# A change to a kernel

A Trainium2 kernel in raw Bass. Each change is traced through the code before it is run; then its result is given, and at the end why.

## The inputs

From the reference program:

~~~python
D_MODEL = 1024
BATCH = 1
SEQ = 128
DEPTH = 1
DEC_BATCH = 1
DEC_SEQ = 1024
PAST_LEN = 128
GRID_W = 64
N_HEADS = 16
HEAD_DIM = 64
D_RWKV = N_HEADS * HEAD_DIM
D_CONV = D_MODEL
CONV_W = 3
D_DECAY_LORA = 64
D_AAA_LORA = 64
D_GATE_LORA = 128
D_FF = 4 * D_MODEL
N_BRANCH = 2
D_IN_PROJ = 3 * D_RWKV + 2 * D_DECAY_LORA + 2 * D_AAA_LORA + D_GATE_LORA + 3 * D_CONV + N_BRANCH * D_MODEL
EPS = 1e-6
LNX_EPS = 64e-5
kernel_name = 'bidir_rwkv7_shortconv_flow_step'
_drawn_inputs = setup_inputs
def setup_inputs(seed: int = 0) -> dict:
    key = jax.random.key(seed)
    ks = jax.random.split(key, 32)
    def nrm(i, shape, scale):
        return scale * jax.random.normal(ks[i], shape, dtype=jnp.float32)
    st_shape = (DEC_BATCH, DEPTH, N_HEADS, HEAD_DIM, HEAD_DIM)
    return {
        'x_prompt': nrm(0, (BATCH, SEQ, D_MODEL), 1.0),
        'x_sample': nrm(1, (DEC_BATCH, DEC_SEQ, D_MODEL), 1.0),
        'state_rwkv_fwd': nrm(2, st_shape, 0.5),
        'state_rwkv_bwd': nrm(3, st_shape, 0.5),
        'c': nrm(4, (DEC_BATCH, D_MODEL), 1.0),
        'c_ctx': nrm(5, (D_MODEL,), 1.0),
        'norm1_g': 1.0 + nrm(6, (DEPTH, D_MODEL), 0.05),
        'norm2_g': 1.0 + nrm(7, (DEPTH, D_MODEL), 0.05),
        'w_ada': nrm(8, (DEPTH, D_MODEL, 6 * D_MODEL), 0.5 * D_MODEL ** -0.5),
        'b_ada': nrm(9, (DEPTH, 6 * D_MODEL), 0.02),
        'w_in': nrm(10, (DEPTH, D_MODEL, D_IN_PROJ), D_MODEL ** -0.5),
        'w0': -1.0 + nrm(11, (DEPTH, 2, D_RWKV), 0.3),
        'w2': nrm(12, (DEPTH, 2, D_DECAY_LORA, D_RWKV), 0.1),
        'a0': nrm(13, (DEPTH, 2, D_RWKV), 0.1),
        'a2': nrm(14, (DEPTH, 2, D_AAA_LORA, D_RWKV), 0.5 * D_AAA_LORA ** -0.5),
        'g2': nrm(15, (DEPTH, D_GATE_LORA, D_RWKV), D_GATE_LORA ** -0.5),
        'k_k': 0.85 + nrm(16, (DEPTH, D_RWKV), 0.05),
        'k_a': 1.0 + nrm(17, (DEPTH, D_RWKV), 0.05),
        'r_k': nrm(18, (DEPTH, N_HEADS, HEAD_DIM), 0.1),
        'lnx_w': 1.0 + nrm(19, (DEPTH, D_RWKV), 0.05),
        'lnx_b': nrm(20, (DEPTH, D_RWKV), 0.02),
        'conv_w': nrm(21, (DEPTH, CONV_W, D_CONV), CONV_W ** -0.5),
        'w_pa': nrm(22, (DEPTH, D_RWKV, D_MODEL), D_RWKV ** -0.5),
        'w_pb': nrm(23, (DEPTH, D_CONV, D_MODEL), D_CONV ** -0.5),
        'w_o': nrm(24, (DEPTH, D_MODEL, D_MODEL), D_MODEL ** -0.5),
        'w_ff1': nrm(25, (DEPTH, D_MODEL, D_FF), D_MODEL ** -0.5),
        'w_ff2': nrm(26, (DEPTH, D_FF, D_MODEL), D_FF ** -0.5),
        'final_norm_g': 1.0 + nrm(27, (D_MODEL,), 0.05),
    }
def setup_inputs(seed=0):
    import zlib
    import numpy as np
    out = dict(_drawn_inputs(seed))
    spreads = {}
    factors = {'state_rwkv_fwd': 8.0,
     'state_rwkv_bwd': 8.0,
     'k_k': 22.925,
     'lnx_w': 8.0,
     'lnx_b': 42.744,
     'norm2_g': 3.048}
    for name, (base, spread) in spreads.items():
        noise = np.random.default_rng([zlib.crc32(name.encode()), seed]).standard_normal(out[name].shape)
        drawn = base * np.exp(spread * noise) if base else spread * noise
        out[name] = __import__('jax').numpy.asarray(drawn.astype(out[name].dtype))
    for name, factor in factors.items():
        out[name] = (out[name] * factor).astype(out[name].dtype)
    return out
~~~

## The kernel

This version passes the check below. Parts that the changes do not touch are left out, as marked.

~~~python
from contextlib import ExitStack
import concourse.bass as bass
from concourse import mybir
F32 = mybir.dt.float32
BF16 = mybir.dt.bfloat16
F32R = mybir.dt.float32r
ALU = mybir.AluOpType
ACT = mybir.ActivationFunctionType
P = 128
D = 1024
KT = D // P
LAT, CTX = 1024, 128
T = LAT + CTX
G = 3
GN = T // G
C = 128
NC_LAT = LAT // C
NC = T // C
PAIRS = 8
HD = 64
ROW = 64
# ... lines 22 to 28 stand in the diff
EPS = 1e-6
LNX_EPS = 64e-5
DECAY = 0.6065306597126334
N_ADA_FIRST = 16
N_PRO = N_ADA_FIRST + 3
PAIR_BLOCKS = 12
N_PAIR0 = N_PRO
# ... lines 36 to 39 left out
N_SPLIT = N_BLOCKS - N_WO0
PK_W2, PK_A2, PK_ST, PK_VEC = 0, 256, 512, 640
V_W0, V_A0, V_KK, V_KA, V_RK, V_CONV, N_VEC = 0, 2, 4, 5, 6, 7, 10
# ... lines 43 to 55 stand in the diff
        self.eng = dict(groups)
        per = {e: G * sum(1 for _, x in TURN if x == e) for e in "AD"}
        first = {e: G * sum(1 for _, x in FIRST if x == e) for e in "AD"}
        self.full0 = (G * len(FIRST) if turns else 0) + G * len(TURN) * i
        self.ev0 = {e: (first[e] if turns else 0) + per[e] * i for e in "AD"}
    def full(self, name, cg):
        return self.full0 + (G * self.groups.index(name) + cg + 1)
    def emptied(self, name, cg=G - 1):
        e = self.eng[name]
        before = self.groups[:self.groups.index(name)]
        return e, self.ev0[e] + (G * sum(1 for n in before if self.eng[n] == e) + cg + 1)
# ... lines 67 to 76 stand in the diff
    def __init__(self, eng, sem):
        self.eng, self.sem, self.n, self.base, self.per = eng, sem, 0, 0, 0
    def step(self, ins):
        ins.then_inc(self.sem, 1)
        self.n += 1
    def settle(self):
        self.eng.wait_ge(self.sem, self.base + self.n)
# ... lines 84 to 90 left out
def flow_step(nc, xs, xp, wblocks, pack, packl, vecs, csil_in, consts, gfin, y_out, yp_out, st_out):
    ctx = ExitStack()
    with ctx:
        def sem(name):
            return ctx.enter_context(nc.semaphore(name))
# ... lines 96 to 98 left out
        banks = [ctx.enter_context(nc.psum_tensor(f"bank{i}", [P, 512], F32)) for i in range(8)]
        def sb(st, name, shape, dt=F32):
            return st.enter_context(nc.sbuf_tensor(name, shape, dt))
        ring = [sb(ctx, f"ring{s}", [P, KT, P]) for s in range(RING)]
        ident = sb(ctx, "ident", [P, P])
        bones = sb(ctx, "bones", [P, P])
        ones = sb(ctx, "ones", [P, P])
        mods = sb(ctx, "mods", [P, 48, 2])
        csil = sb(ctx, "csil", [P, KT, 2])
# ... lines 108 to 114 left out
        xn = sb(pair_st, "xn", [P, KT, T])
# ... lines 116 to 132 left out
        pk = sb(pw, "pk", [P, PK])
        pl = sb(pw, "pl", [P, PL])
        half = sb(pw, "half", [P, 6])
        rt, kt, kk, kds, yf = (sb(pw, n, [P, T]) for n in ("rt", "kt", "kk", "kds", "yf"))
        yb = kk
        vp = sb(pw, "vp", [P, NC, 2, P])
        vn = sb(pw, "vn", [P, NC, P])
        ar = [sb(pw, f"ar{d}", [P, NC, 2, C]) for d in range(2)]
        bk = [sb(pw, f"bk{d}", [P, NC, 2, C]) for d in range(2)]
        mid, emid, gstep = ([sb(pw, f"{n}{d}", [P, NC]) for d in range(2)] for n in ("mid", "emid", "gstep"))
        sfin = sb(pw, "sfin", [P, 2, HD])
        cct, cv = (sb(pw, n, [P, T]) for n in ("cct", "cv"))
        urp = [sb(pw, f"urp{d}", [P, 2, P]) for d in range(2)]
        up = urp
        state = [[sb(pw, f"state{d}{q}", [P, P]) for q in range(2)] for d in range(2)]
# ... lines 148 to 150 left out
        thw = [sb(tmpst, f"thw{d}", [P, T]) for d in range(2)]
        tha = [sb(tmpst, f"tha{d}", [P, T]) for d in range(2)]
        cum, en, tmp, gat = (sb(tmpst, n, [P, T]) for n in ("cum", "en", "tmp", "gat"))
# ... lines 154 to 185 left out
        squares = mix_raw[:, :, :].rearrange("p k t -> p (k t)")
        fss = sb(fin, "fss", [P, NC, 2])
# ... lines 188 to 194 stand in the diff
            fin_full fin_sq fin_sum fin_std fin_free fin_out gf_in""".split()
        S = {n: ctx.enter_context(nc.semaphore(n)) for n in names}
        w_full = [ctx.enter_context(nc.semaphore(f"w_full{s}")) for s in range(RING)]
        ev = {e: ctx.enter_context(nc.semaphore(f"emptied_by_{e}")) for e in "AD"}
# ... lines 199 to 206 left out
        def cols(cg):
            return slice(cg * GN, (cg + 1) * GN)
# ... lines 209 to 214 left out
        def _(sp):
            def load(b, slot):
                sp.dma_start(ring[slot][:], wblocks[b]).then_inc(w_full[slot], 16)
# ... lines 218 to 226 left out
            sp.dma_start(cst[:], consts[:, K_OFF:]).then_inc(S["mask_in"], 16)
            for b in range(RING, N_PRO + RING):
                if b - RING < N_ADA_FIRST:
                    sp.wait_ge(S["ada1_full"], b - RING + 1)
                else:
                    sp.wait_ge(S["pro_full"], 2 * G * KT + G * (b - RING - N_ADA_FIRST + 1))
                load(b, b % RING)
            def turn(tu, p, behind):
                if behind is not None:
                    sp.wait_ge(S["s0_ok"], 2 * p)
                sp.dma_start(pk[:], pack[p]).then_inc(S["pk_in"], 16)
# ... lines 238 to 259 stand in the diff
                    sp.dma_start(st_out[d, p], sfin[:, d, :]).then_inc(S["sf_out"], 16)
            def spill_branch(tu, p):
                sp.wait_ge(ev["D"], tu.emptied("g2")[1])
                sp.dma_start(xa_d[p], yf[:]).then_inc(S["xa_out"], 16)
# ... lines 264 to 267 left out
            sp.wait_ge(ev["D"], last.ev0["D"])
            sp.dma_start(pl[:], packl[PAIRS - 1]).then_inc(S["pl_in"], 16)
# ... lines 270 to 280 left out
        def _(pool):
# ... lines 282 to 348 left out
            for i in range(NC):
                pool.wait_ge(S["fin_free"], 2 * i + 2)
                dst = y_out[i * P:(i + 1) * P, :] if i < NC_LAT else yp_out
# ... lines 352 to 354 left out
        def _(pe):
            def mm(out, lhsT, rhs, start, stop):
                return nc.tensor.matmul(out, lhsT, rhs, start=start, stop=stop)
            def weights(b, it=0, per=0):
                pe.wait_ge(w_full[b % RING], it * (16 * per // RING) + 16 * (b // RING + 1))
                return ring[b % RING]
# ... lines 361 to 388 left out
            for b in range(3):
                w = weights(N_ADA_FIRST + b)
                for cg in range(G):
# ... lines 392 to 394 left out
                    for k in range(KT):
                        ins = mm(banks[n % WAVE][:, :GN], w[:, k, :], xn[:, k, cols(cg)], k == 0, k == KT - 1)
# ... lines 397 to 469 stand in the diff
                        if next(filler, "end") == "end":
                            return
# ... lines 472 to 504 left out
                def gram(j, h, d):
                    c = chunk(d, j)
                    n = 4 * NC * p + (4 * j + 2 * h + d)
                    if h or d:
                        pe.wait_ge(S["gram_ok"], n)
                    elif j:
                        pe.wait_ge(S["tok_ok"], NC * p + j)
                    pe.wait_ge(S["pad_ok"], n + 1)
                    rhs = ar[d][:, c, :, :].rearrange("p a t -> p (a t)")
                    mm(banks[3][:, 0:2 * P], bkp[d][h][:, 0:C], rhs, True, True)
                    mm(banks[3][:, 2 * P:4 * P], bkp[d][h][:, C:2 * C], rhs, True, True).then_inc(S["gram_full"], 1)
                def token_major(j):
                    pe.wait_ge(S["gram_ok"], 4 * NC * p + (4 * j + 4))
                    for d in range(2):
                        for x in range(2):
                            ins = nc.tensor.transpose(banks[3][:, (2 * d + x) * P:(2 * d + x + 1) * P], bk[d][:, chunk(d, j), x, :], ident[:])
                    ins.then_inc(S["tok_full"], 1)
                def invert(j, lev, h, part):
# ... lines 523 to 530 left out
                    elif part == "left":
                        pe.wait_ge(S["tc_ok"], n)
                        mm(o, ltc[q][h][:], tc[h][:], True, True).then_inc(S["p1_full"], 1)
                    else:
                        pe.wait_ge(S["p1_ok"], n)
                        pe.wait_ge(S["xtb_ok"], n)
                        mm(o, p1[h][:], xtb[h][:], True, True).then_inc(S["dt_full"], 1)
                for h in range(2):
                    for d in range(2):
                        gram(0, h, d)
                token_major(0)
                for j in range(NC):
# ... lines 543 to 549 stand in the diff
                            gram(j + 1, 1, 0)
                        for h in range(2):
                            invert(j, lev, h, "left")
# ... lines 553 to 577 stand in the diff
            first = Turn(FIRST, False)
            for _ in first_projections(first, 0):
                pass
# ... lines 581 to 642 left out
        def _(act):
            A = nc.scalar.activation
# ... lines 645 to 653 left out
            for c in range(KT):
                if c >= 2:
                    act.wait_ge(S[f"xt_out{c % 2}"], 16 * (c // 2))
                for cg in range(G):
                    n = G * c + cg
                    act.wait_ge(S["pro_full"], n + 1)
                    A(xt_s[:, c % 2, cols(cg)], banks[n % WAVE][:, :GN], ACT.Copy).then_inc(S["pro_act"], 1)
            for b, (dst, f, sc) in enumerate(((wl, ACT.Tanh, 1.0), (al, ACT.Copy, 1.0), (gl, ACT.Tanh, 0.5))):
                for cg in range(G):
                    n = G * (2 * KT + b) + cg
                    act.wait_ge(S["pro_full"], n + 1)
                    A(dst[:, cols(cg)], banks[n % WAVE][:, :GN], f, scale=sc).then_inc(S["pro_act"], 1)
            def empty(tu, name, out, func, **kw):
                for cg in range(G):
                    act.wait_ge(S["pj_full"], tu.full(name, cg))
                    A(out(cg), banks[cg][:, :GN], func, **kw).then_inc(ev["A"], 1)
# ... lines 670 to 702 stand in the diff
                act.wait_ge(S["exp_ok"], 8 * it + (4 * d + 1))
                A(cum[:], cum[:], ACT.Exp).then_inc(S["exp_ok"], 1)
                A(thw[d][:], thw[d][:], ACT.Exp).then_inc(S["exp_ok"], 1)
                A(emid[d][:], mid[d][:], ACT.Exp).then_inc(S["exp_ok"], 1)
            def scan(p, tu):
                def at(j, d):
                    return 2 * NC * p + (2 * j + d + 1)
                def pads(j):
                    for h in range(2):
                        hs = slice(h * HD, (h + 1) * HD)
# ... lines 713 to 719 left out
                def outputs(j, d):
# ... lines 721 to 724 left out
                    A((yf, yb)[d][:, c * C:(c + 1) * C], banks[6 + d][:, 3 * P:4 * P], ACT.Copy).then_inc(S["y_ok"], 1)
# ... lines 726 to 731 left out
                        else:
                            outputs(j, d)
# ... lines 734 to 744 stand in the diff
                tokens(0)
                for j in range(NC):
                    if j + 1 < NC:
                        pads(j + 1)
                    for lev in range(3):
# ... lines 750 to 765 stand in the diff
                act.wait_ge(S["s0_ok"], 2 * i + 2)
                scan(i, tu)
                prepare(tu, i + 1, i)
            act.wait_ge(S["s0_ok"], 2 * PAIRS)
            scan(PAIRS - 1, None)
            prepare(Turn(LAST, True, PAIRS - 1), None, PAIRS - 1)
            def high(b, it=0, per=0, before=0):
                slot = (N_WO0 + b) % RING
                act.wait_ge(w_full[slot], it * (16 * per // RING) + 16 * ((N_WO0 + b) // RING + 1))
# ... lines 775 to 793 left out
            for m in range(KT):
                act.wait_ge(S["xs_ok"], m + 1)
                for a, b, kind in ((0, LAT, 0), (LAT, T, 1)):
                    ins = A(xn2_raw[:, m, a:b], xn2_raw[:, m, a:b], ACT.Identity,
                            scale=mul2[:, m, kind:kind + 1], bias=mods[:, 24 + m, kind:kind + 1])
# ... lines 799 to 823 left out
        def _(dve):
            V = nc.vector
            ch = Chain(dve, S["dve_chain"])
            mul, add, sub = ALU.mult, ALU.add, ALU.subtract
            stt = V.scalar_tensor_tensor
# ... lines 829 to 867 left out
            V.tensor_scalar(gl[:], gl[:], 0.5, 0.5, mul, add).then_inc(S["lora_ok"], 1)
            dve.wait_ge(S["zero_ok"], 1)
            ch.settle()
            def par(i):
                return pk[:, PK_VEC + i:PK_VEC + i + 1]
            def full(tu, name, cg):
                dve.wait_ge(S["pj_full"], tu.full(name, cg))
            def filled(tu, name):
                e, n = tu.emptied(name)
                dve.wait_ge(ev[e], n)
# ... lines 878 to 886 stand in the diff
                        o, x = o[:, ::-1], x[:, ::-1]
                    ch.step(V.tensor_tensor_scan(o, ones[:], x, 0.0, mul, add))
                ch.settle()
                end = C - 1 if d == 0 else 0
                ch.step(V.tensor_scalar(mid[d][:], a3(cum[:])[:, :, end:end + 1].rearrange("p c t -> p (c t)"), 0.5, None, mul))
                ch.settle()
                ch.step(V.tensor_tensor(a3(cum[:]), a3(cum[:]), bc(mid[d][:], C), sub))
# ... lines 894 to 908 stand in the diff
                ch.step(V.tensor_tensor(ar[d][:, :, 0, :], a3(kk[:]), a3(thw[d][:]), mul))
                dve.wait_ge(S["exp_ok"], 8 * it + (4 * d + 4))
# ... lines 911 to 957 stand in the diff
                    ch.settle()
# ... lines 959 to 1002 stand in the diff
                        return
                    dve.wait_ge(S["sy_full"], 2 * NC * p + (2 * j + d + 1))
                    o = banks[6 + d]
                    if j < NC_LAT:
# ... lines 1007 to 1009 left out
                        stt(new[:], new[:], gstep[d][:, c:c + 1], bones[:], mul, mul).then_inc(S["s_ok"], 1)
                    else:
                        for h in range(2):
                            hs = slice(h * HD, (h + 1) * HD)
# ... lines 1014 to 1017 left out
                def gram(j, h, d):
                    dve.wait_ge(S["gram_full"], 4 * NC * p + (4 * j + 2 * h + d + 1))
                    V.tensor_tensor(gmat[j % 2][d][h][:].rearrange("p (x a) t -> p x (a t)", x=2),
                                    banks[3][:, :].rearrange("p (x a) -> p x a", x=2),
                                    gmask[:, d:d + 1, :].to_broadcast([P, 2, 2 * P]), mul).then_inc(S["gram_ok"], 1)
# ... lines 1023 to 1025 left out
                for j in range(NC):
                    q = j % 2
                    for lev in range(LEVELS):
                        at = NL * NC * p + (NL * j + 2 * lev + 1)
                        for h in range(2):
                            dve.wait_ge(S["tr_full"], at + h)
                            V.tensor_tensor(tc[h][:], banks[4 + h][:, 0:P], trim[:, lev, :], mul).then_inc(S["tc_ok"], 1)
                        if lev in (3, 4) and j + 1 < NC:
                            gram(j + 1, lev - 3, 0)
                        for h in range(2):
                            dve.wait_ge(S["p1_full"], at + h)
                            V.tensor_tensor(p1[h][:], banks[4 + h][:, 0:P], offm[:, lev, :], mul).then_inc(S["p1_ok"], 1)
                        if j and lev == 2:
                            for d in range(2):
                                states(j - 1, d)
                        if lev in (3, 4) and j + 1 < NC:
                            gram(j + 1, lev - 3, 1)
# ... lines 1043 to 1057 stand in the diff
            ch.step(V.tensor_tensor(mul2[:], mul2[:], bc(vec[:, 56:64], 2), mul))
            V.tensor_scalar(hgt1[:], mods[:, 16:24, :], 0.5, None, mul).then_inc(S["o_free"], WAVE)
            dve.wait_ge(S["o_free"], WAVE)
            ch.settle()
            def mix_low(it, s, cg):
                dve.wait_ge(S["hi_ok"], 2 * G * it + (G * s + cg + 1))
                m = 2 * it + s
                V.tensor_tensor(mix_lo[:, m, cols(cg)], mix_raw[:, m, cols(cg)], mix_hi[:, m, cols(cg)].bitcast(F32), sub).then_inc(S["mix_ok"], 1)
# ... lines 1066 to 1153 left out
    for lev in range(LEVELS):
# ... lines 1155 to 1166 left out
def kernel(x_prompt, x_sample, state_rwkv_fwd, state_rwkv_bwd, c, c_ctx, norm1_g, norm2_g, w_ada, b_ada, w_in,
# ... lines 1168 to 1171 left out
    def col(w, n):
        return w[:, n * P:(n + 1) * P].reshape(KT, P, P).transpose(1, 0, 2).reshape(P, KT * P)
    wi, wada = np.asarray(w_in)[0], np.asarray(w_ada)[0]
    r1, r2, ro = np.asarray(w_pa)[0], np.asarray(w_pb)[0], np.asarray(w_o)[0]
# ... lines 1176 to 1183 stand in the diff
    for e in range(FFE):
        blocks += [col(f1, e * HB + m) for m in range(HB)]
# ... lines 1186 to 1213 left out
    ins = [nc.dram_tensor(n, a.shape, mybir.dt.from_np(a.dtype), kind="ExternalInput").ap() for n, a in arrays.items()]
# ... lines 1215 to 1220 left out
~~~

## The check

Each version is built for the chip and then run in the instruction-level simulator with its race detector on. The run must end, and the outputs must be finite and agree with the reference within bounds. A version can fail by a data race, a semaphore race, a deadlock, NaN or inf, wrong values, a read of memory that it has not written, or a refusal by the build. The simulator fills memory that was never written with NaN and refuses most reads of bytes that still belong to an earlier tile.

## Change 1, to the kernel above

~~~diff
--- before.py
+++ after.py
@@ -22,7 +22,7 @@
 FFE = 8
 HB = 4
 WAVE = 6
-CH_PAIR = 71
+CH_PAIR = 62
 POOL_PAIR = 36
 RING = 4
 LEVELS = 6
@@ -43,13 +43,14 @@
 PK = PK_VEC + N_VEC
 PL_G2, PL_W, PL_B, PL = 0, 128, 129, 130
 K_ID, K_BO, K_ONE, K_OFF, K_TRI, K_M1, K_GM, K_ALL = [P * n for n in (0, 1, 2, 3, 9, 15, 16, 20)]
-TURN = [("r", "A"), ("k", "A"), ("v", "A"), ("w0", "A"), ("a0", "A"), ("w1", "A"), ("a1", "A"), ("ks", "D"),
-        ("bon", "A"), ("vt", "D"), ("za", "A"), ("mu", "D"), ("zb", "A"), ("var", "A"), ("g2", "D"),
-        ("cc", "A"), ("ch", "D"), ("cb", "D")]
+FILL = [("r", "A"), ("k", "A"), ("v", "A"), ("cc", "A"), ("ch", "D"), ("cb", "D")]
+TURN = FILL + [("ks", "A"), ("bon", "A"), ("w0", "A"), ("a0", "A"), ("w1", "A"), ("a1", "A"), ("vt", "D"),
+               ("za", "A"), ("mu", "D"), ("zb", "A"), ("var", "A"), ("g2", "D")]
 BEHIND = ("bon", "vt", "mu", "var", "g2")
 FIRST = [g for g in TURN if g[0] not in BEHIND]
 LAST = [g for g in TURN if g[0] in BEHIND]
-STREAM = ["r", "k", "v", "za", "zb", "cc", "ch", "cb"]
+STREAM = ["r", "k", "v", "cc", "ch", "cb", "za", 0, 1, "zb", 2, 3]
+PIECE = 8
 class Turn:
     def __init__(self, groups, turns, i=0):
         self.groups = [n for n, _ in groups]
@@ -67,10 +68,10 @@
     def freed(self, name, cg):
         i = self.groups.index(name)
         if i:
-            return self.emptied(self.groups[i - 1], cg)
+            return [self.emptied(self.groups[i - 1], cg)]
         if isinstance(self.full0, int) and self.full0 == 0:
-            return None
-        return "D", self.ev0["D"] + (cg + 1 - G)
+            return []
+        return [(e, self.ev0[e] + (cg + 1 - G)) for e in "AD"]
 def chunk(d, j):
     return j if d == 0 or j == NC_LAT else NC_LAT - 1 - j
 class Chain:
@@ -188,7 +189,7 @@
         frs = sb(fin, "frs", [P, NC])
         fin.close()
         names = """x_in cst_in mask_in pro_full pro_act pro_dve xt_out0 xt_out1 cst_ok ss_ok rs_a1 xnrm_ok csil_a csil_ok ada1_full
-            zero_ok lora_ok pk_in pl_in pj_full half_ok ada_full ada_ok kksq_ok nrms_ok lw_ok exp_ok prod_ok yc_ok vp_ok
+            zero_ok lora_ok pk_in pl_in pj_full half_ok ada_full ada_ok kksq_ok logw_ok kf_ok kd_ok lw_ok exp_ok prod_ok yc_ok vp_ok
             ysq_ok s0_ok gram_full gram_ok tok_full tok_ok pad_ok xt0_ok xtb_ok tr_full tc_ok p1_full p1_ok dt_full xt_ok tri_ok
             ur_full ur_ok u_full u_ok sy_full s_ok y_ok sf_ok xb_out xa_out ga_out sf_out act_chain dve_chain
             pool_chain ab_in gt_in xt_in0 xt_in1 wh_ok wl_ok o_full o_free raw_ok hi_ok mix_ok sq_ok acc_ok sum_full rs_a2 xs_ok raw2_ok n2hi_ok n2_ok hsq_ok hhi_ok h_ok
@@ -238,22 +239,21 @@
                 if behind is not None:
                     sp.wait_ge(ev["D"], tu.ev0["D"])
                     sp.dma_start(pl[:], packl[behind]).then_inc(S["pl_in"], 16)
-                for k in range(RING, PAIR_BLOCKS + RING):
-                    name = STREAM[k - RING] if k - RING < len(STREAM) else None
-                    if name:
+                for k, name in enumerate(STREAM):
+                    if isinstance(name, str):
                         sp.wait_ge(S["pj_full"], tu.full(name, G - 1))
                     else:
-                        sp.wait_ge(S["ada_full"], 4 * p + (k - RING - len(STREAM) + 1))
-                    load(PAIR_BLOCKS * p + (N_PAIR0 + k), (N_PAIR0 + k) % RING)
+                        sp.wait_ge(S["ada_full"], 4 * p + name + 1)
+                    load(PAIR_BLOCKS * p + (N_PAIR0 + RING + k), (N_PAIR0 + k) % RING)
                     if name in ("za", "zb", "cb"):
                         e, n = tu.emptied(name)
                         dst, src, out = {"za": (ga_d, gat, "ga_out"), "zb": (gb_d, gat, "ga_out"), "cb": (xb_d, cv, "xb_out")}[name]
                         sp.wait_ge(ev[e], n)
                         sp.dma_start(dst[p], src[:]).then_inc(S[out], 16)
-                    if name == "v" and behind is not None:
+                    if name == "cb" and behind is not None:
                         spill_states(behind)
-                    if name == "zb" and behind is not None:
-                        spill_branch(tu, behind)
+                if behind is not None:
+                    spill_branch(tu, behind)
             def spill_states(p):
                 sp.wait_ge(S["sf_ok"], 4 * p + 4)
                 for d in range(2):
@@ -397,73 +397,74 @@
                     ins.then_inc(S["pro_full"], 1)
             pe.wait_ge(S["pro_act"], G * (KT + 3))
             pe.wait_ge(S["lora_ok"], 1)
-            def fills(tu, name, nb, it):
+            def fills(tu, name, it):
                 w = None
                 for cg in range(G):
-                    n = 0
-                    for i in range(G if name == "v" else 1):
-                        for k in range(KT):
-                            if n == 0:
-                                if cg == 0:
-                                    w = weights(N_PAIR0 + nb, it, PAIR_BLOCKS)
-                                free = tu.freed(name, cg)
-                                if free:
-                                    pe.wait_ge(ev[free[0]], free[1])
-                            n += 1
-                            if name == "v":
+                    for n in range(PIECE):
+                        if n == 0:
+                            if cg == 0:
+                                w = weights(N_PAIR0 + STREAM.index(name), it, PAIR_BLOCKS)
+                            for e, count in tu.freed(name, cg):
+                                pe.wait_ge(ev[e], count)
+                        if name == "v":
+                            for x in range(G * n, G * n + G):
+                                i, k = x // KT, x % KT
                                 t = cg * G + i
                                 ins = mm(banks[cg][:, i * P:(i + 1) * P], xn[:, k, t * P:(t + 1) * P], w[:, k, :], k == 0, k == KT - 1)
-                            else:
-                                ins = mm(banks[cg][:, :GN], w[:, k, :], xn[:, k, cols(cg)], k == 0, k == KT - 1)
-                            if k == KT - 1 and i == (G if name == "v" else 1) - 1:
-                                ins.then_inc(S["pj_full"], 1)
-                            yield
+                        else:
+                            ins = mm(banks[cg][:, :GN], w[:, n, :], xn[:, n, cols(cg)], n == 0, n == KT - 1)
+                        if n == PIECE - 1:
+                            ins.then_inc(S["pj_full"], 1)
+                        yield
             def project(tu, name, it):
-                for _ in fills(tu, name, STREAM.index(name), it):
+                for _ in fills(tu, name, it):
                     pass
+            def modulation(it, b):
+                w = weights(N_PAIR0 + STREAM.index(b), it, PAIR_BLOCKS)
+                for k in range(KT):
+                    ins = mm(banks[7][:, 2 * b:2 * b + 2], w[:, k, :], csil[:, k, :], k == 0, k == KT - 1)
+                ins.then_inc(S["ada_full"], 1)
             def single(tu, name, lhsT, rhs):
                 for cg in range(G):
-                    e, n = tu.freed(name, cg)
-                    pe.wait_ge(ev[e], n)
+                    for e, n in tu.freed(name, cg):
+                        pe.wait_ge(ev[e], n)
                     mm(banks[cg][:, :GN], lhsT, rhs[:, cols(cg)], True, True).then_inc(S["pj_full"], 1)
             def prepare(tu, it, behind):
+                if it is not None:
+                    pe.wait_ge(S["kksq_ok"], it + 1)
+                    single(tu, "ks", bones[:], tmp)
+                if behind is not None:
+                    pe.wait_ge(S["prod_ok"], behind + 1)
+                    single(tu, "bon", bones[:], kds)
                 if it is not None:
                     pe.wait_ge(S["pk_in"], 16 * it + 16)
                     for d in range(2):
                         single(tu, f"w{d}", pk[:, PK_W2 + d * P:PK_W2 + (d + 1) * P], wl)
                         single(tu, f"a{d}", pk[:, PK_A2 + d * P:PK_A2 + (d + 1) * P], al)
-                    pe.wait_ge(S["kksq_ok"], it + 1)
-                    single(tu, "ks", bones[:], tmp)
-                if behind is not None:
-                    pe.wait_ge(S["prod_ok"], behind + 1)
-                    single(tu, "bon", bones[:], kds)
+                if behind is not None:
                     for cg in range(G):
-                        e, n = tu.freed("vt", cg)
-                        pe.wait_ge(ev[e], n)
+                        for e, n in tu.freed("vt", cg):
+                            pe.wait_ge(ev[e], n)
                         for i in range(G):
                             for h in range(2):
                                 ins = mm(banks[cg][:, i * P:(i + 1) * P], vp[:, cg * G + i, h, :], ident[:], h == 0, h == 1)
                         ins.then_inc(S["pj_full"], 1)
                 if it is not None:
                     project(tu, "za", it)
+                    modulation(it, 0)
+                    modulation(it, 1)
                 if behind is not None:
                     pe.wait_ge(S["yc_ok"], behind + 1)
                     single(tu, "mu", bones[:], yf)
                 if it is not None:
                     project(tu, "zb", it)
+                    modulation(it, 2)
+                    modulation(it, 3)
                 if behind is not None:
                     pe.wait_ge(S["ysq_ok"], behind + 1)
                     single(tu, "var", bones[:], cct)
                     pe.wait_ge(S["pl_in"], 16 * behind + 16)
                     single(tu, "g2", pl[:, PL_G2:PL_G2 + P], gl)
-                if it is not None:
-                    for name in ("cc", "ch", "cb"):
-                        project(tu, name, it)
-                    for b in range(4):
-                        w = weights(N_PAIR0 + 8 + b, it, PAIR_BLOCKS)
-                        for k in range(KT):
-                            ins = mm(banks[7][:, 2 * b:2 * b + 2], w[:, k, :], csil[:, k, :], k == 0, k == KT - 1)
-                        ins.then_inc(S["ada_full"], 1)
             def scan(p, filler):
                 def fill(n):
                     for _ in range(n):
@@ -543,7 +544,7 @@
                     for lev in range(LEVELS):
                         for h in range(2):
                             invert(j, lev, h, "turn")
-                        fill(3 if lev == LEVELS - 1 else 2)
+                        fill(1)
                         if lev == 3 and j + 1 < NC:
                             gram(j + 1, 0, 0)
                         if lev == 4 and j + 1 < NC:
@@ -553,25 +554,31 @@
                         if j and lev < 3:
                             for d in range(2):
                                 (serial_ur, serial_u, serial_sy)[lev](j - 1, d)
-                        if lev == 3 and j + 1 < NC:
-                            gram(j + 1, 0, 1)
-                        if lev == 4 and j + 1 < NC:
-                            gram(j + 1, 1, 1)
-                        if lev == 5 and j + 1 < NC:
-                            token_major(j + 1)
+                        if j + 1 < NC:
+                            if lev in (1, 3, 4, 5):
+                                fill(1)
+                            if lev == 3:
+                                gram(j + 1, 0, 1)
+                            if lev == 4:
+                                gram(j + 1, 1, 1)
+                            if lev == 5:
+                                token_major(j + 1)
                         for h in range(2):
                             invert(j, lev, h, "right")
+                        fill(1)
                 for stage in (serial_ur, serial_u, serial_sy):
                     for d in range(2):
                         if stage is serial_ur:
                             pe.wait_ge(S["tok_ok"], NC * p + NC)
                         stage(NC - 1, d)
-                fill(PAIRS * 100)
+                    fill(2)
+                for _ in filler:
+                    pass
             def none():
                 return iter(())
             def first_projections(tu, it):
-                for name in ("r", "k", "v"):
-                    yield from fills(tu, name, STREAM.index(name), it)
+                for name, _ in FILL:
+                    yield from fills(tu, name, it)
             def begin(p):
                 pe.wait_ge(S["s0_ok"], 2 * p + 2)
                 pe.wait_ge(S["vp_ok"], p + 1)
@@ -670,33 +677,44 @@
             def prepare(tu, it, behind):
                 if it is not None:
                     act.wait_ge(S["half_ok"], it + 1)
+                    A(tmp[:], kt[:], ACT.Square, scale=pk[:, PK_VEC + V_KK:PK_VEC + V_KK + 1]).then_inc(S["kksq_ok"], 1)
+                    empty(tu, "ks", lambda cg: en[:, cols(cg)], ACT.Sqrt)
+                if behind is not None:
+                    empty(tu, "bon", lambda cg: cct[:, cols(cg)], ACT.Copy)
+                if it is not None:
                     for d in range(2):
                         empty(tu, f"w{d}", lambda cg: thw[d][:, cols(cg)], ACT.Tanh, scale=0.5, bias=half[:, d:d + 1])
+                        act.wait_ge(ev["A"], tu.emptied(f"w{d}")[1])
+                        A(thw[d][:], thw[d][:], ACT.Copy, scale=-0.5 * DECAY, bias=-0.5 * DECAY).then_inc(S["logw_ok"], 1)
                         empty(tu, f"a{d}", lambda cg: tha[d][:, cols(cg)], ACT.Tanh, scale=0.5, bias=half[:, 2 + d:3 + d])
-                    act.wait_ge(ev["D"], tu.emptied("ks")[1])
-                    A(en[:], en[:], ACT.Sqrt).then_inc(S["nrms_ok"], 1)
-                if behind is not None:
-                    empty(tu, "bon", lambda cg: cct[:, cols(cg)], ACT.Copy)
-                if it is not None:
+                        if d == 0:
+                            act.wait_ge(S["pj_full"], tu.full("ks", G - 1))
+                            k_factor(tu, 0)
                     decays(it, 0)
+                    act.wait_ge(S["kd_ok"], 2 * it + 1)
+                    k_factor(tu, 1)
                     if behind is not None:
                         act.wait_ge(S["pj_full"], tu.full("vt", G - 1))
                     for h in range(2):
                         hs = slice(h * HD, (h + 1) * HD)
                         ins = A(vp[:, :, h, hs], vn[:, :, hs], ACT.Copy)
                     ins.then_inc(S["vp_ok"], 1)
+                    if behind is not None:
+                        act.wait_ge(S["ga_out"], 32 * it)
                     empty(tu, "za", lambda cg: gat[:, cols(cg)], ACT.Tanh, scale=0.5)
+                    decays(it, 1)
+                if behind is not None:
+                    act.wait_ge(ev["D"], tu.emptied("mu")[1])
+                    A(cct[:], yf[:], ACT.Square).then_inc(S["ysq_ok"], 1)
+                if it is not None:
                     act.wait_ge(S["ga_out"], 32 * it + 16)
-                    decays(it, 1)
                     empty(tu, "zb", lambda cg: gat[:, cols(cg)], ACT.Tanh, scale=0.5)
                 if behind is not None:
                     empty(tu, "var", lambda cg: cct[:, cols(cg)], ACT.Sqrt, scale=1.0 / HD, bias=eps_t[:, 1:2])
-                if it is not None:
-                    if behind is not None:
-                        act.wait_ge(ev["D"], tu.emptied("g2")[1])
-                    empty(tu, "cc", lambda cg: cct[:, cols(cg)], ACT.Copy)
-                if behind is not None:
                     act.wait_ge(S["xa_out"], 16 * behind + 16)
+            def k_factor(tu, d):
+                act.wait_ge(ev["A"], tu.emptied(f"a{d}")[1])
+                A(tmp[:], tha[d][:], ACT.Identity, scale=half[:, 4:5], bias=half[:, 5:6]).then_inc(S["kf_ok"], 1)
             def decays(it, d):
                 act.wait_ge(S["lw_ok"], 2 * it + d + 1)
                 A(en[:], cum[:], ACT.Exp, scale=-1.0).then_inc(S["exp_ok"], 1)
@@ -734,11 +752,11 @@
                 def tokens(j):
                     act.wait_ge(S["tok_full"], NC * p + j + 1)
                     A(tok[j % 2][:].rearrange("p d x c -> p (d x c)"), banks[3][:, :], ACT.Copy).then_inc(S["tok_ok"], 1)
-                def projected(j):
-                    if tu is None:
+                def projected(n):
+                    name, cg = FILL[n // G][0], n % G
+                    if tu is None or FILL[n // G][1] != "A":
                         return
-                    name, cg = "rkv"[j // G], j % G
-                    dst = vn[:, cg * G:(cg + 1) * G, :].rearrange("p t v -> p (t v)") if name == "v" else (rt if name == "r" else kt)[:, cols(cg)]
+                    dst = {"r": rt, "k": kt, "cc": cct}[name][:, cols(cg)] if name != "v" else vn[:, cg * G:(cg + 1) * G, :].rearrange("p t v -> p (t v)")
                     act.wait_ge(S["pj_full"], tu.full(name, cg))
                     A(dst, banks[cg][:, :GN], ACT.Copy).then_inc(ev["A"], 1)
                 pads(0)
@@ -750,16 +768,17 @@
                         if j:
                             serial(j - 1, lev)
                     if j + 1 < NC:
-                        projected(j)
+                        projected(2 * j)
                         tokens(j + 1)
+                        projected(2 * j + 1)
                 for lev in range(3):
                     serial(NC - 1, lev)
-                projected(NC - 1)
             first = Turn(FIRST, False)
             empty(first, "r", lambda cg: rt[:, cols(cg)], ACT.Copy)
             empty(first, "k", lambda cg: kt[:, cols(cg)], ACT.Copy)
             act.wait_ge(S["zero_ok"], 1)
             empty(first, "v", lambda cg: vn[:, cg * G:(cg + 1) * G, :].rearrange("p t v -> p (t v)"), ACT.Copy)
+            empty(first, "cc", lambda cg: cct[:, cols(cg)], ACT.Copy)
             prepare(first, 0, None)
             with act.Fori(0, PAIRS - 1) as i:
                 tu = Turn(TURN, True, i)
@@ -878,9 +897,7 @@
             def a3(x):
                 return x.rearrange("p (c t) -> p c t", t=C)
             def direction(tu, it, d):
-                filled(tu, f"a{d}")
-                ch.step(V.tensor_scalar(thw[d][:], thw[d][:], -0.5 * DECAY, -0.5 * DECAY, mul, add))
-                ch.settle()
+                dve.wait_ge(S["logw_ok"], 2 * it + d + 1)
                 for c in range(NC):
                     o, x = (cum[:, c * C:(c + 1) * C], thw[d][:, c * C:(c + 1) * C])
                     if d == 1:
@@ -894,15 +911,15 @@
                 ch.settle()
                 V.tensor_tensor(thw[d][:], cum[:], thw[d][:], sub).then_inc(S["lw_ok"], 1)
                 kd = kds if d == 0 else tmp
-                ch.step(V.tensor_scalar(tmp[:], tha[d][:], half[:, 4:5], half[:, 5:6], mul, add))
-                ch.step(V.tensor_scalar(tha[d][:], tha[d][:], -0.5, -0.5, mul, add))
+                dve.wait_ge(S["kf_ok"], 2 * it + d + 1)
+                V.tensor_tensor(kd[:], tmp[:], kt[:], mul).then_inc(S["kd_ok"], 1)
+                filled(tu, f"a{d}")
+                ch.step(stt(tha[d][:], tha[d][:], 1.0, kk[:], add, mul))
                 ch.settle()
-                ch.step(V.tensor_tensor(kd[:], tmp[:], kt[:], mul))
-                ch.step(V.tensor_tensor(tha[d][:], tha[d][:], kk[:], mul))
-                ch.settle()
+                dve.wait_ge(S["kd_ok"], 2 * it + d + 1)
                 dve.wait_ge(S["exp_ok"], 8 * it + (4 * d + 1))
                 ch.step(V.tensor_tensor(bk[d][:, :, 1, :], a3(kd[:]), a3(en[:]), mul))
-                ch.step(V.tensor_tensor(bk[d][:, :, 0, :], a3(tha[d][:]), a3(en[:]), mul))
+                ch.step(stt(bk[d][:, :, 0, :], a3(tha[d][:]), -0.5, a3(en[:]), mul, mul))
                 dve.wait_ge(S["exp_ok"], 8 * it + (4 * d + 2))
                 ch.step(V.tensor_tensor(ar[d][:, :, 1, :], a3(rt[:]), a3(cum[:]), mul))
                 dve.wait_ge(S["exp_ok"], 8 * it + (4 * d + 3))
@@ -911,47 +928,74 @@
                 g = gstep[d][:, 0:NC_LAT - 1] if d == 0 else gstep[d][:, 1:NC_LAT]
                 ch.step(V.tensor_tensor(g, emid[d][:, 0:NC_LAT - 1], emid[d][:, 1:NC_LAT], mul))
                 ch.settle()
+            def halves(it):
+                dve.wait_ge(S["pk_in"], 16 * it + 16)
+                ch.step(V.tensor_scalar(half[:, 0:4], pk[:, PK_VEC + V_W0:PK_VEC + V_W0 + 4], 0.5, None, mul))
+                ch.step(V.tensor_scalar(half[:, 4:5], par(V_KA), 0.5, None, mul))
+                V.tensor_scalar(half[:, 5:6], par(V_KA), -0.5, 1.0, mul, add).then_inc(S["half_ok"], 1)
+            def branch_b(tu, it, part):
+                grid, line = [[x[:, a:b].rearrange("p (r w) -> p r w", w=w) for x in (cct, cv)] for a, b, w in ((0, LAT, ROW), (LAT, T, CTX))]
+                if part < 3:
+                    e, n = tu.emptied("cc", part)
+                    dve.wait_ge(ev[e], n)
+                    full(tu, "ch", part)
+                    V.tensor_tensor(cct[:, cols(part)], banks[part][:, :GN], cct[:, cols(part)], mul).then_inc(ev["D"], 1)
+                elif part == 3:
+                    halves(it)
+                    dve.wait_ge(ev["D"], tu.emptied("ch")[1])
+                    ch.step(V.tensor_scalar(cv[:], cct[:], par(V_CONV + 1), None, mul))
+                elif part == 4:
+                    ch.settle()
+                    for (u, o), w in ((grid, ROW), (line, CTX)):
+                        ch.step(stt(o[:, :, 1:w], u[:, :, 0:w - 1], par(V_CONV), o[:, :, 1:w], mul, add))
+                elif part == 5:
+                    ch.settle()
+                    for (u, o), w in ((grid, ROW), (line, CTX)):
+                        ch.step(stt(o[:, :, 0:w - 1], u[:, :, 1:w], par(V_CONV + 2), o[:, :, 0:w - 1], mul, add))
+                else:
+                    cg = part - 6
+                    if cg == 0:
+                        ch.settle()
+                    full(tu, "cb", cg)
+                    V.tensor_tensor(cv[:, cols(cg)], banks[cg][:, :GN], cv[:, cols(cg)], mul).then_inc(ev["D"], 1)
             def prepare(tu, it, behind):
                 if behind is not None:
                     dve.wait_ge(S["y_ok"], 2 * NC * behind + 2 * NC)
                     V.tensor_tensor(yf[:], yf[:], yb[:], add).then_inc(S["yc_ok"], 1)
                 if it is not None:
-                    dve.wait_ge(S["pk_in"], 16 * it + 16)
-                    ch.step(V.tensor_scalar(half[:, 0:4], pk[:, PK_VEC + V_W0:PK_VEC + V_W0 + 4], 0.5, None, mul))
-                    ch.step(V.tensor_scalar(half[:, 4:5], par(V_KA), 0.5, None, mul))
-                    V.tensor_scalar(half[:, 5:6], par(V_KA), -0.5, 1.0, mul, add).then_inc(S["half_ok"], 1)
+                    filled(tu, "ks")
+                    ch.step(V.tensor_scalar(en[:], en[:], 1e-6, None, ALU.max))
+                    ch.settle()
+                    ch.step(V.reciprocal(en[:], en[:]))
+                    ch.settle()
                     if behind is not None:
                         dve.wait_ge(S["yc_ok"], behind + 1)
-                    filled(tu, "k")
-                    ch.step(V.tensor_scalar(kk[:], kt[:], par(V_KK), None, mul))
+                    ch.step(stt(kk[:], kt[:], par(V_KK), en[:], mul, mul))
                     ch.settle()
-                    V.tensor_tensor(tmp[:], kk[:], kk[:], mul).then_inc(S["kksq_ok"], 1)
-                    for cg in range(G):
-                        full(tu, "ks", cg)
-                        V.tensor_scalar(en[:, cols(cg)], banks[cg][:, :GN], 1e-12, None, ALU.max).then_inc(ev["D"], 1)
+                    if behind is not None:
+                        full(tu, "bon", G - 1)
+                    direction(tu, it, 0)
                 if behind is not None:
                     filled(tu, "bon")
+                    if it is not None:
+                        dve.wait_ge(S["xb_out"], 16 * it + 16)
                     for cg in range(G):
                         full(tu, "vt", cg)
                         V.tensor_tensor(cv[:, cols(cg)], banks[cg][:, :GN], cct[:, cols(cg)], mul).then_inc(ev["D"], 1)
-                if it is not None:
-                    dve.wait_ge(S["nrms_ok"], it + 1)
-                    ch.step(V.reciprocal(en[:], en[:]))
-                    ch.settle()
-                    ch.step(V.tensor_tensor(kk[:], kk[:], en[:], mul))
-                    ch.settle()
-                    direction(tu, it, 0)
-                if behind is not None:
                     for cg in range(G):
                         full(tu, "mu", cg)
                         stt(yf[:, cols(cg)], banks[cg][:, :GN], -1.0 / HD, yf[:, cols(cg)], mul, add).then_inc(ev["D"], 1)
-                    dve.wait_ge(ev["D"], tu.emptied("mu")[1])
-                    V.tensor_tensor(cct[:], yf[:], yf[:], mul).then_inc(S["ysq_ok"], 1)
                 if it is not None:
                     direction(tu, it, 1)
                     ch.step(V.tensor_tensor(kds[:], kds[:], tmp[:], add))
                     ch.settle()
                     stt(kds[:], kds[:], par(V_RK), rt[:], mul, mul).then_inc(S["prod_ok"], 1)
+                    for d in range(2):
+                        c = chunk(d, 0)
+                        for h in range(2):
+                            hs = slice(h * HD, (h + 1) * HD)
+                            ins = V.tensor_scalar(state[d][0][hs, hs], pk[hs, PK_ST + d * HD:PK_ST + (d + 1) * HD], emid[d][hs, c:c + 1], None, mul)
+                        ins.then_inc(S["s0_ok"], 1)
                 if behind is not None:
                     filled(tu, "var")
                     ch.step(V.reciprocal(cct[:], cct[:]))
@@ -959,44 +1003,19 @@
                     ch.step(V.tensor_tensor(yf[:], yf[:], cct[:], mul))
                     ch.settle()
                     dve.wait_ge(S["pl_in"], 16 * behind + 16)
-                    ch.step(V.tensor_scalar(yf[:], yf[:], pl[:, PL_W:PL_W + 1], pl[:, PL_B:PL_B + 1], mul, add))
-                    ch.settle()
-                    ch.step(V.tensor_tensor(yf[:], yf[:], cv[:], add))
+                    ch.step(stt(yf[:], yf[:], pl[:, PL_W:PL_W + 1], cv[:], mul, add))
                     ch.settle()
                     for cg in range(G):
                         full(tu, "g2", cg)
-                        V.tensor_tensor(yf[:, cols(cg)], banks[cg][:, :GN], yf[:, cols(cg)], mul).then_inc(ev["D"], 1)
+                        stt(yf[:, cols(cg)], yf[:, cols(cg)], pl[:, PL_B:PL_B + 1], banks[cg][:, :GN], add, mul).then_inc(ev["D"], 1)
                 if it is not None:
-                    filled(tu, "cc")
-                    for cg in range(G):
-                        full(tu, "ch", cg)
-                        V.tensor_tensor(cct[:, cols(cg)], banks[cg][:, :GN], cct[:, cols(cg)], mul).then_inc(ev["D"], 1)
-                    dve.wait_ge(ev["D"], tu.emptied("ch")[1])
-                    ch.step(V.tensor_scalar(cv[:], cct[:], par(V_CONV + 1), None, mul))
-                    ch.settle()
-                    for a, b, w in ((0, LAT, ROW), (LAT, T, CTX)):
-                        u, o = (x[:, a:b].rearrange("p (r w) -> p r w", w=w) for x in (cct, cv))
-                        ch.step(stt(o[:, :, 1:w], u[:, :, 0:w - 1], par(V_CONV), o[:, :, 1:w], mul, add))
-                        ch.settle()
-                        ch.step(stt(o[:, :, 0:w - 1], u[:, :, 1:w], par(V_CONV + 2), o[:, :, 0:w - 1], mul, add))
-                        ch.settle()
-                    dve.wait_ge(S["ga_out"], 32 * it + 32)
-                    for d in range(2):
-                        c = chunk(d, 0)
-                        for h in range(2):
-                            hs = slice(h * HD, (h + 1) * HD)
-                            ins = V.tensor_scalar(state[d][0][hs, hs], pk[hs, PK_ST + d * HD:PK_ST + (d + 1) * HD], emid[d][hs, c:c + 1], None, mul)
-                        ins.then_inc(S["s0_ok"], 1)
-                    for cg in range(G):
-                        full(tu, "cb", cg)
-                        V.tensor_tensor(cv[:, cols(cg)], banks[cg][:, :GN], cv[:, cols(cg)], mul).then_inc(ev["D"], 1)
                     dve.wait_ge(S["ada_full"], 4 * it + 4)
                     V.tensor_tensor(mods[:, bass.ds(4 * it + 16, 4), :], banks[7][:, 0:8].rearrange("p (b c) -> p b c", c=2),
                                     bc(vec[:, bass.ds(4 * it + 16, 4)], 2), add).then_inc(S["ada_ok"], 1)
-                    dve.wait_ge(S["xb_out"], 16 * it + 16)
                 if behind is not None:
                     dve.wait_ge(S["sf_out"], 32 * behind + 32)
-            def scan(p):
+            spread = {(6, 5): 0, (7, 2): 1, (7, 5): 2, (8, 0): 3, (8, 1): 4, (8, 2): 5, (8, 4): 6, (8, 5): 7}
+            def scan(p, tu, it):
                 def states(j, d):
                     q, c = j % 2, chunk(d, j)
                     if j == NC_LAT - 1:
@@ -1043,15 +1062,23 @@
                         for h in range(2):
                             dve.wait_ge(S["dt_full"], at + h)
                             V.tensor_tensor(xt[q][h][:], banks[4 + h][:, 0:P], xt[q][h][:], add).then_inc(S["xt_ok"], 1)
+                        if tu is not None and (j, lev) in spread:
+                            branch_b(tu, it, spread[j, lev])
                 for d in range(2):
                     states(NC - 1, d)
-            prepare(Turn(FIRST, False), 0, None)
+                if tu is not None:
+                    branch_b(tu, it, 8)
+            first = Turn(FIRST, False)
+            for part in range(9):
+                branch_b(first, 0, part)
+            prepare(first, 0, None)
             with dve.Fori(0, PAIRS - 1) as i:
+                tu = Turn(TURN, True, i)
                 ch.enter(i, CH_PAIR)
-                scan(i)
-                prepare(Turn(TURN, True, i), i + 1, i)
+                scan(i, tu, i + 1)
+                prepare(tu, i + 1, i)
             ch.leave(PAIRS - 1)
-            scan(PAIRS - 1)
+            scan(PAIRS - 1, None, None)
             prepare(Turn(LAST, True, PAIRS - 1), None, PAIRS - 1)
             ch.step(V.tensor_scalar(mul2[:], mods[:, 32:40, :], 1.0, None, add))
             ch.settle()
@@ -1176,8 +1203,8 @@
     f1, f2 = np.asarray(w_ff1)[0], np.asarray(w_ff2)[0]
     blocks = [col(wada, n) for n in range(N_ADA_FIRST)] + [col(wi, 24 + n) for n in range(3)]
     for p in range(PAIRS):
-        blocks += [col(wi, n + p) for n in (0, 8, 16, 51, 59, 35, 43, 27)]
-        blocks += [col(wada, N_ADA_FIRST + 4 * p + n) for n in range(4)]
+        first = {"r": 0, "k": 8, "v": 16, "cb": 27, "cc": 35, "ch": 43, "za": 51, "zb": 59}
+        blocks += [col(wi, first[n] + p) if isinstance(n, str) else col(wada, N_ADA_FIRST + 4 * p + n) for n in STREAM]
     for m in range(KT):
         blocks += [col(r1, m), col(r2, m)]
     blocks += [col(ro, m) for m in range(KT)]
~~~

### Trace

1. The hunks in order.
- `CH_PAIR` 71 to 62.
- `TURN` reordered. `FILL` holds r, k, v, cc, ch, cb. "ks" moves to "A". `STREAM` gains the modulation blocks 0 to 3.
- `freed` returns a list, for index 0 on both engines.
- Semaphores: `nrms_ok` goes; `logw_ok`, `kf_ok`, `kd_ok` come.
- SP `turn`: the ring walk follows `STREAM`; the spills move.
- PE: `fills` in 8 pieces, `modulation` (bank 7), a new `prepare` order, new fill points in `scan`.
- ACT: Square into `tmp`, Sqrt into `en`, `k_factor`, `cct` filled inside `scan`.
- DVE: `direction` shortened; `halves`, `branch_b` (`cct`, `cv`, `half`) run inside `scan` through `spread`; the `xb_out` wait moves.
- Host: blocks built from `STREAM`.

2. Does 62 match the chain? Before: halves 2, kk 1, reciprocal and product 2, two directions of 21, `kds` 1, var 4, convolution 5, total 57. The remaining 14 would be one step per state of j = 0..6 and d, in partly omitted lines. Now: halves 2, en and kk 3, directions 2 × 17 (9 scans, mid, sub, tha, two bk, two ar, g), `kds` 1, var 3, convolution 5, total 48; 48 + 14 = 62. The count agrees.

3. Do the `ev` counts follow program order? A per turn is 13 groups, 39; D is ch, cb, vt, mu, g2, 15. FIRST gives A 33, D 6. ACT empties r, k, v, cc, ks, bon, w0, a0, w1, a1, za, zb, var; DVE empties ch, cb, vt, mu, g2. Both match, as does PE's order of groups. For "r" in turn 0, bank cg was last read by zb on A, and the list holds `("A", 33 + cg - 2)`; in later turns g2 on D is covered. Closed.

4. Can the fills deadlock? Each (group, cg) is 8 pieces, 144 in all. PE spends 12 + 4 = 16 per j for j = 0..7, 12 at j = 8, then 2 after each serial stage: 128 + 12 + 6 = 146. Units 2j and 2j+1 belong to chunk j. At j = 4, unit 8 needs unit 5, emptied by `projected(2 * j + 1)` at j = 2; unit 9 needs unit 6, emptied at the end of ACT's j = 3. For D: unit 12 (ch 0) ends at (6, lev 3), read at (6,5); unit 13 at the end of j = 6, read at (7,2); unit 14 at (7, lev 3), read at (7,5). Unit 15 starts at (7, lev 3) and needs ch 0, already emptied. Unit 17 completes with the fill after `serial_u`, before the final `sy_full` that `states(NC - 1, d)` needs. No cycle.

5. Ring: loads at `STREAM` position k wait for that block's own `pj_full` or `4 * p + name + 1`. PE consumes r, k, v, cc, ch, cb, za, 0, 1, zb, 2, 3, and the host emits the same list. Slots advance 12 per pair, 48 per `w_full`. Closed.

6. `tmp`: ACT Square reads `kt`, written by ACT itself. It waits `half_ok`, which DVE raises after `tu.emptied("cc", part)`, later in A than k, so the read is ordered. PE ks reads `tmp`; `k_factor(tu, 0)` waits `pj_full` of ks at G-1. `k_factor(tu, 1)` waits `kd_ok` 2·it+1, after DVE's read. DVE's in-place write of `tha` follows `kf_ok`. All close.

7. Values: (tanh+1)·kk·(-0.5)·en equals the old form. Sqrt then max 1e-6 equals max 1e-12 then Sqrt. (yf·W + cv + B)·g2 is kept. The `stt` with a bank has one PSUM input, legal for VectorE. `ACT.Copy` takes immediate scale and bias; the Trainium skill allows immediates for both.

8. `cct`: ACT's cc write in `scan` comes after `xa_out`, hence after g2 and the var reads. Its bon write follows ks, whose banks wait for cb, after the convolution reads. `ysq` waits for mu, after vt. Closed. `half` and `pk`: rewritten at (8,0) or after `s0_ok`, past all readers of the previous pair.

9. `gat`: za waits `ga_out` 32·it, zb 32·it+16. For it = 0 the za wait would be 0, so skipping it is harmless.

10. `cv` is read by the SP DMA `sp.dma_start(dst[p], src[:]).then_inc(S[out], 16)` at "cb". Who waits for it before `cv` is rewritten? Previously `dve.wait_ge(S["xb_out"], 16 * it + 16)` ended every `prepare` with an `it`, including the first. Now the wait stands under `if behind is not None:` then `if it is not None:`.
- Turn i ≥ 0, it = i+1: wait 16·(i+1)+16, then vt writes `cv`. Ordered.
- First: `prepare(first, 0, None)` has behind None, so no wait for `xb_out` 16. The loop then enters `scan(0, tu, 1)`. At (8,0), `branch_b(tu, 1, 3)` executes `V.tensor_scalar(cv[:], cct[:], par(V_CONV + 1), None, mul)`, rewriting all of `cv`.
The first later wait on `xb_out` is for 32, after that write.

11. Is the pair-0 DMA ordered some other way? Before the write DVE waits for cc, ch and `pk_in` 32. The `pk_in` DMA is issued by SP after the cb spill, but SP itself never waits on `xb_out` in the printed turn. ACT's `ga_out` waits concern other DMAs. The Trainium skill's DMA page says completion is not FIFO per issuing engine, and that the ordering an author has is the completion semaphore. It also says that within one SDMA engine's queue a later completed descriptor implies the earlier one finished reading, so with equal spray the chip might be safe here; a checker that orders DMAs only by semaphores sees a read and a write with no edge. SP lines 264 to 267 and the Pool lines are left out.

12. Bank 7: modulation follows za, which waits on vt and so on `y_ok` of the previous pair. Its DVE read precedes `ada_ok`.

13. Weighing: counts, fills, ring and arithmetic close. The one open access is DVE's write of `cv` in the scan of pair 0 against the DMA reading `cv` into `xb_d[0]`, whose wait was removed for the first pair only. It arises on every schedule as a missing edge, though the DMA would normally be long finished, so values would stay right. The forecast is a data race; the remaining doubt is whether queue order behind `pk_in` counts as ordering.

Verdict before the run: it fails with a data race (chance of passing: 30 in 100).

### Result

The version passed the check.

## Why change 1 passed

A near version failed with a data race:

~~~text
RaceCondition: Single-core race (core 0)
WRITE(kds) without proper synchronization with prior op READ(kds) which is PE instruction #1479, but this WRITE is only synchronized with PE instructions through #1472.
Prior Instruction I-4459 :  PE Matmult wait:S[emptied_by_A]>=R[PE_tmp_4456] out=[dt.float32@bank0_set:[[512, 128], [1, 384]]] in=[dt.float32@kds_set:[[1152, 128], [1, 384]], dt.float32@bones_set:[[128, 128], [1, 128]]] start_tensor_calc=True stop_tensor_calc=True tile_size=(128, 128) tile_position=(0, 0)  update:S[pj_full]++1
[cut]
~~~

From that version to this one:

~~~diff
--- before.py
+++ after.py
@@ -45,5 +45,5 @@
 K_ID, K_BO, K_ONE, K_OFF, K_TRI, K_M1, K_GM, K_ALL = [P * n for n in (0, 1, 2, 3, 9, 15, 16, 20)]
 FILL = [("r", "A"), ("k", "A"), ("v", "A"), ("cc", "A"), ("ch", "D"), ("cb", "D")]
-TURN = FILL + [("ks", "A"), ("w0", "A"), ("a0", "A"), ("w1", "A"), ("a1", "A"), ("bon", "A"), ("vt", "D"),
+TURN = FILL + [("ks", "A"), ("bon", "A"), ("w0", "A"), ("a0", "A"), ("w1", "A"), ("a1", "A"), ("vt", "D"),
                ("za", "A"), ("mu", "D"), ("zb", "A"), ("var", "A"), ("g2", "D")]
 BEHIND = ("bon", "vt", "mu", "var", "g2")
@@ -434,4 +434,8 @@
                     pe.wait_ge(S["kksq_ok"], it + 1)
                     single(tu, "ks", bones[:], tmp)
+                if behind is not None:
+                    pe.wait_ge(S["prod_ok"], behind + 1)
+                    single(tu, "bon", bones[:], kds)
+                if it is not None:
                     pe.wait_ge(S["pk_in"], 16 * it + 16)
                     for d in range(2):
@@ -439,6 +443,4 @@
                         single(tu, f"a{d}", pk[:, PK_A2 + d * P:PK_A2 + (d + 1) * P], al)
                 if behind is not None:
-                    pe.wait_ge(S["prod_ok"], behind + 1)
-                    single(tu, "bon", bones[:], kds)
                     for cg in range(G):
                         for e, n in tu.freed("vt", cg):
@@ -678,4 +680,7 @@
                     A(tmp[:], kt[:], ACT.Square, scale=pk[:, PK_VEC + V_KK:PK_VEC + V_KK + 1]).then_inc(S["kksq_ok"], 1)
                     empty(tu, "ks", lambda cg: en[:, cols(cg)], ACT.Sqrt)
+                if behind is not None:
+                    empty(tu, "bon", lambda cg: cct[:, cols(cg)], ACT.Copy)
+                if it is not None:
                     for d in range(2):
                         empty(tu, f"w{d}", lambda cg: thw[d][:, cols(cg)], ACT.Tanh, scale=0.5, bias=half[:, d:d + 1])
@@ -686,7 +691,4 @@
                             act.wait_ge(S["pj_full"], tu.full("ks", G - 1))
                             k_factor(tu, 0)
-                if behind is not None:
-                    empty(tu, "bon", lambda cg: cct[:, cols(cg)], ACT.Copy)
-                if it is not None:
                     decays(it, 0)
                     act.wait_ge(S["kd_ok"], 2 * it + 1)
@@ -971,4 +973,6 @@
                     ch.step(stt(kk[:], kt[:], par(V_KK), en[:], mul, mul))
                     ch.settle()
+                    if behind is not None:
+                        full(tu, "bon", G - 1)
                     direction(tu, it, 0)
                 if behind is not None:
~~~

The fragile place is `kds`. For the pair behind, PE multiplies it in `single(tu, "bon", bones[:], kds)`; for the next pair, DVE overwrites it in `direction(tu, it, 0)` through `V.tensor_tensor(kd[:], tmp[:], kt[:], mul)`. This change moves that direction ahead of `filled(tu, "bon")`, which preceded it in the old kernel. The replacement is `full(tu, "bon", G - 1)`: DVE waits until PE's third bon product has raised `pj_full`.

The near version lacks that wait and places bon after a1. There `kf_ok`, which waits for the emptied a0, was the last tie to PE. The message's #1472 against #1479 fits: three w1 products, three a1 products, then bon's first, which writes bank 0. The rule comes from the message: a compute engine's write needs a semaphore path to another compute engine's earlier read.

With bon ahead of w0 on PE and ACT, DVE can wait early without a cycle. Bon needs only `prod_ok` from the previous pair and banks that ACT empties after ks; ACT's bon copy needs no result of `direction`.

`cv` of pair 0 also holds, likely through `pk_in` 32: `pack[1]` is loaded on SP's queue after the cb spill, and the DMA page says that within one queue of one SDMA engine a later completed descriptor implies earlier ones finished reading.

On a chip. No chip run of this version is shown, and a pass in the simulator leaves that open.

The trace in hindsight. Steps 11 and 13 went wrong. Step 11 cited the right sentence, that a later completed descriptor implies earlier ones have finished reading, and then set it aside for an assumed checker that "orders DMAs only by semaphores". The hazard is a write after a DMA's read, which that sentence covers when both transfers use the same engines. `halves(it)` waits `pk_in` for 32 before the `cv` write in the same part, and SP issues `sp.dma_start(pk[:], pack[p])` for pair 1 after the cb spill. That both transfers spray alike is likely, both SBUF sides having 128 partitions. Step 13 then called the missing edge certain on every schedule, which the pass refutes.

Step 2 counts the chain step on `kds`, but no step checked who still reads it, although the diff moves `direction(tu, it, 0)` ahead of `filled(tu, "bon")` and adds `full(tu, "bon", G - 1)`. The fill counts, ring order and chain sum recount correctly.

To carry over. When a writer is moved ahead of an old wait, find the other engine's last read of that buffer and the wait that now covers it. For a compute write after a DMA's read, check whether a later DMA on the same queue and engines has been waited for.
